# A change to a kernel

A Trainium2 kernel in raw Bass. Each change is traced through the code before it is run; then its result is given, and at the end why.

## The inputs

From the reference program:

~~~python
D_MODEL = 1024
BATCH = 1
SEQ = 512
DEPTH = 2
D_FF = 2816
MLSTM_HEADS = 4
MLSTM_HEAD_DIM = 64
MLSTM_WIDTH = MLSTM_HEADS * MLSTM_HEAD_DIM
MLSTM_CHUNK = 64
SSM_HEADS = 8
SSM_HEAD_DIM = 64
SSM_WIDTH = SSM_HEADS * SSM_HEAD_DIM
SSM_STATE = 128
SSM_GROUPS = 2
SSM_CONV = 4
SSM_CONV_DIM = SSM_WIDTH + 2 * SSM_GROUPS * SSM_STATE
SSM_CHUNK = 128
DIFF_HEADS = 4
DIFF_QK_DIM = 32
DIFF_V_DIM = 64
DIFF_WIDTH = DIFF_HEADS * DIFF_V_DIM
Q_BLOCK = 128
REL_BUCKETS = 32
REL_MAX_DIST = 128
D_MIX = MLSTM_WIDTH + SSM_WIDTH + DIFF_WIDTH
IN_SPLIT_SIZES = (MLSTM_WIDTH, MLSTM_WIDTH, MLSTM_WIDTH, MLSTM_WIDTH, MLSTM_HEADS, MLSTM_HEADS,
                  SSM_WIDTH, SSM_CONV_DIM, SSM_HEADS,
                  2 * DIFF_HEADS * DIFF_QK_DIM, 2 * DIFF_HEADS * DIFF_QK_DIM, DIFF_WIDTH)
D_IN = sum(IN_SPLIT_SIZES)
NORM_EPS = 1e-6
DEPTH_2 = 1
GRID_W = 64
CTX_LEN = 256
MIX_WIDTH = D_MODEL
DN_WIDTH = MIX_WIDTH // 2
DN_HEADS = 4
DN_HEAD_DIM = DN_WIDTH // DN_HEADS
def setup_inputs(seed=0):
    out = dict(first_inputs(seed))
    for name, value in second_inputs(seed + 1).items():
        if name != "x":
            out[name + "_2"] = value
    return out
def setup_inputs(seed=0):
    import zlib
    import numpy as np
    out = dict(_drawn_inputs(seed))
    spreads = {}
    factors = {'ssm_conv_b': 5.277,
     'ctx_2': 6.973,
     'c_ctx_2': 8.0,
     'b_mod_2': 8.0,
     'norm1_2': 8.0,
     'norm2_2': 8.0,
     'a_log_2': 3.73,
     'dn_norm_2': 8.0,
     'pool_scale_2': 4.297,
     'norm_f_2': 2.827}
    for name, (base, spread) in spreads.items():
        noise = np.random.default_rng([zlib.crc32(name.encode()), seed]).standard_normal(out[name].shape)
        drawn = base * np.exp(spread * noise) if base else spread * noise
        out[name] = __import__('jax').numpy.asarray(drawn.astype(out[name].dtype))
    for name, factor in factors.items():
        out[name] = (out[name] * factor).astype(out[name].dtype)
    return out
~~~

## The kernel

This version passes the check below. Parts that the changes do not touch are left out, as marked.

~~~python
import math
import numpy as np
import concourse.bass as bass
import concourse.mybir as mybir
from concourse.alu_op_type import AluOpType as ALU
F32 = mybir.dt.float32
FR = mybir.dt.float32r
U32 = mybir.dt.uint32
ACT = mybir.ActivationFunctionType
AX = mybir.AxisListType.X
T = 512
D = 1024
# ... lines 13 to 20 left out
SLOT = 2048
CONSTS = ["ident", "one", "b32", "GE", "GT", "LE", "LT", "NEGU", "I2"]
def const_arrays():
# ... lines 24 to 39 left out
    for g, w in enumerate((2, 4, 8, 16)):
# ... lines 41 to 47 left out
        cnt = ((hr - lr)[:, None] * (hc - lc)[None, :]).astype(np.float64).reshape(512)
        box[g] = (np.kron(R, C) - np.diag(cnt)).T
        inv[g] = 1.0 / cnt
    box = box.reshape(4, 4, 128, 512).transpose(0, 2, 1, 3).reshape(4, 128, 2048)
    return k, oh, neg.astype(np.float32), np.ascontiguousarray(box), np.tile(inv.reshape(1, 2048), (128, 1)).astype(np.float32)
COLS = [(f"{n}{l}", w) for l in range(2) for n, w in
        (("n1_", 8), ("nm_", 8), ("n2_", 8), ("cw_", 32), ("cb_", 8), ("qw_", 1), ("kw_", 1), ("yw_", 8))] + [
    ("norm1", 8), ("norm2", 8), ("cw2", 48), ("psc", 4), ("bmod", 48), ("normf", 8)]
ROWS = [(f"{n}{l}", w) for l in range(2) for n, w in
        (("gb_", 64), ("al_", 32), ("D_", 8), ("lam_", 128))] + [
    ("al2", 8), ("dtb2", 8), ("dn", 128)]
def offsets(spec):
    out, at = {}, 0
    for n, w in spec:
        out[n] = (at, w)
        at += w
    return out, at
class Count:
    def __init__(self, nc, name, k):
        self.sem, self.n, self.value, self.k = nc.alloc_semaphore(name), 0, {}, k
    def tick(self, key, by=1):
        self.n += by
        assert self.value.setdefault(key, self.n) == self.n, key
        return self.sem, by
    def at(self, key):
        return self.sem, (self.value.get(key, 1) if self.k.counting else self.value[key])
class Part:
    def __init__(self, count, name):
        self.count, self.name = count, name
    def tick(self, key, by=1):
        return self.count.tick((self.name, key), by)
    def at(self, key):
        return self.count.at((self.name, key))
class Eng:
    def __init__(self, h):
        self.h, self.seen = h, {}
    def wait_ge(self, *points):
        for sem, v in points:
            if self.seen.get(sem.name, 0) < v:
                self.seen[sem.name] = v
                self.h.wait_ge(sem, v)
class Quiet:
    def __getattr__(self, name):
        return lambda *a, **kw: self
class Ring:
    def __init__(self, k, name, slots, before=None):
        self.slots, self.count, self.released = slots, 0, {}
        self.landed = [k.count(f"{name}{i}") for i in range(len(slots))]
        self.before = before or {}
    def reserve(self, m):
        self.count += m
        return self.count - m
    def place(self, n):
        return n % len(self.slots)
    def last(self, n):
        return n - len(self.slots)
    def free(self, e, n):
        i = self.place(n)
        if n >= len(self.slots):
            for c, key in self.released.get(self.last(n), ()):
                e.wait_ge(c.at(key))
        else:
            for c, key in self.before.get(i, ()):
                e.wait_ge(c.at(key))
    def load(self, e, n, src, w=SLOT):
        i = self.place(n)
        self.free(e, n)
        e.h.dma_start(self.slots[i][:, 0:w], src).then_inc(*self.landed[i].tick(n, 16))
    def at(self, n):
        return self.landed[self.place(n)].at(n)
    def slot(self, n, w=SLOT):
        return self.slots[self.place(n)][:, 0:w]
# ... lines 120 to 126 stand in the diff
    def joined(self, k, a, b):
        a, b = self.slots[a], self.slots[b]
        at = [k.where[x[0].tensor.name] + x[0].offset for x in (a, b)]
        return len(a) == len(b) == 1 and at[0] + SLOT == at[1]
    def place(self, n):
        m = n - len(self.slots)
        return n if m < 0 else self.turns[m % len(self.turns)]
    def last(self, n):
        m = n - len(self.slots)
        return self.turns[m] if m < len(self.turns) else n - len(self.turns)
    def load(self, e, n, src):
        i, c = self.place(n), 0
        self.free(e, n)
        for part in self.slots[i]:
# ... lines 141 to 149 stand in the diff
            self.both[n + 1] = n
        else:
            self.load(e, n, src[:, 0:SLOT])
            self.load(e, n + 1, src[:, SLOT:2 * SLOT])
# ... lines 154 to 159 stand in the diff
            if a in self.wide:
                c += 4 * (n & 1)
                return self.wide[a][:, c * 512:c * 512 + 512]
        for part in self.slots[self.place(n)]:
            if c * 512 < part.shape[1]:
                return part[:, c * 512:c * 512 + 512]
            c -= part.shape[1] // 512
def mm(e, out, l, r, start=True, stop=True):
    return e.h.matmul(out, l, r, start=start, stop=stop)
def mm3(e, out, l, r, start, stop):
    mm(e, out, l[0], r[0], start, False)
    mm(e, out, l[0], r[1], False, False)
    return mm(e, out, l[1], r[0], False, stop)
def tt(e, out, a, b, op):
    return e.h.tensor_tensor(out, a, b, op)
def ts(e, out, a, s1, op0, s2=None, op1=None):
    if op1 is None:
        return e.h.tensor_scalar(out, a, s1, None, op0)
    return e.h.tensor_scalar(out, a, s1, s2, op0, op1)
def stt(e, out, a, s, b, op0, op1):
    return e.h.scalar_tensor_tensor(out, a, s, b, op0, op1)
def act(e, out, a, f, bias=0.0, scale=1.0, acc=None):
    if acc is not None:
        return e.h.activation(out, a, f, bias=bias, scale=scale, accum_out=acc)
    return e.h.activation(out, a, f, bias=bias, scale=scale)
def v3(ap, a):
    return ap.rearrange("p (a b) -> p a b", a=a)
def v4(ap, a, b):
    return ap.rearrange("p (a b c) -> p a b c", a=a, b=b)
class Space:
    def __init__(self, *regions):
        self.regions, self.used = regions, [0] * len(regions)
    def get(self, n):
        n = (n + 7) // 8 * 8
        for i, r in enumerate(self.regions):
            if self.used[i] + n <= r.shape[1]:
                self.used[i] += n
                return r[:, self.used[i] - n:self.used[i]]
        raise MemoryError(n)
class Kernel:
    def __init__(self, nc, A, out_x):
        self.nc, self.A, self.out_x, self.counting = nc, A, out_x, True
        self.counts, self.top, self.where, self.nbuf, self.unit_log = {}, 0, {}, 0, []
        self.NM = 53000 + SLOT
        self.memu = nc.alloc_sbuf_tensor_at("memu", [128, 192], U32, offset=MEM_AT + 4 * self.NM)
        self.bank = [nc.alloc_psum_tensor(f"ps{i}", [128, 512], F32) for i in range(8)]
        al = self.al
        self.ring = Ring(self, "w_landed", [al(SLOT) for _ in range(NSLOT)])
        self.kst = al(128 * len(CONSTS))
        self.K = {n: self.kst[:, i * 128:(i + 1) * 128] for i, n in enumerate(CONSTS)}
        self.CO = {n: i * 128 for i, n in enumerate(CONSTS)}
        self.sel = al(512)
        self.coff, cn = offsets(COLS)
        self.roff, rn = offsets(ROWS)
        self.cols, self.oms = al(cn), al(16)
        self.rowsf = al(max(rn, SLOT))
        self.rows = self.rowsf[:, 0:rn]
        self.MOD = v3(al(96), 48)
        self.A1, self.A2, self.Ac = al(8), al(8), al(8)
        self.ms, self.warm = al(8), al(8)
        self.sw = v3(self.fr(al(1024)), 32)
        self.swh, self.swl = self.sw[:, :, 0:16], self.sw[:, :, 16:32]
        self.xT = v3(al(4096), 8)
        self.hTf = al(4096)
        self.hT = v3(self.hTf, 8)
        self.rstd = al(512)
# ... lines 226 to 232 left out
        self.early = self.at(self.NM - SLOT, SLOT)
        self.base = self.top
        self.w_hi, self.w_lo, self.w_used = self.count("w_hi"), self.count("w_lo"), self.count("w_used")
# ... lines 236 to 240 left out
    def count(self, name):
        if name not in self.counts:
            self.counts[name] = Count(self.nc, name, self)
        return self.counts[name]
    def at(self, a, n, dt=F32):
        h = self.nc.alloc_sbuf_tensor_at(f"b{self.nbuf}", [128, n], dt, offset=MEM_AT + 4 * a)
        self.nbuf += 1
        self.where[h.name] = a
        return h[:, :]
    def al(self, n):
# ... lines 251 to 254 left out
        assert self.top <= self.NM - SLOT, (self.top, self.NM)
        return self.at(a, n)
    def reset(self, to=None):
        self.top = self.base if to is None else to
# ... lines 259 to 272 left out
class Stage:
    def __init__(self, k, kind, name):
        self.k, self.name = k, name
        self.P, self.S, self.V, self.G = (Part(k.count(f"{kind}_{n}"), name) for n in ("sums", "acts", "vecs", "pools"))
# ... lines 277 to 288 left out
    def __init__(self, kind, n, half, src, tag, nf=8):
        self.kind, self.n, self.half, self.src, self.tag, self.nf = kind, n, half, src, tag, nf
class Dense(Stage):
    after, presplit = None, False
# ... lines 293 to 296 left out
    def add(self, kind, src, w, tag, nf=8):
        n = self.k.ring.reserve(1)
# ... lines 299 to 314 left out
    def load_sp(self, e, i):
        it = self.items[i]
        if it.half == 0:
            self.k.ring.load(e, it.n, *it.src)
    def views(self, i):
        it, u = self.items[i], (self.g0 + i) % 3
        slot = self.k.ring.slot(it.n, it.src[1])
# ... lines 322 to 332 left out
    def split_act(self, e, i):
        hi, lo, src = self.views(i)
        e.wait_ge(self.k.ring.at(self.items[i].n))
# ... lines 336 to 341 left out
    def split_lo(self, e, i):
        hi, lo, src = self.views(i)
        e.wait_ge(self.S.at(("hi", i)))
        tt(e, lo, src, hi.bitcast(F32), ALU.subtract).then_inc(*self.lower(i).tick(("lo", i)))
        if self.items[i].half:
            self.k.ring.released[self.items[i].n] = [(self.lower(j), ("lo", j)) for j in (i - 1, i)]
# ... lines 348 to 353 left out
    def fm_pe(self, e, i, bank, n, src, ready, order=range(8)):
# ... lines 355 to 361 left out
    def tok_pe(self, e, i, bank, src, ready, tiles=(0, 1)):
        half = self.items[i].half
        w = [self.views(j) for j in (i - half, i - half + 1)]
        for t in [2 * half + j for j in tiles]:
            c = slice(t * 128, t * 128 + 128)
# ... lines 367 to 415 left out
    def scale_act(self, e, bank, n, dst, full=None):
# ... lines 417 to 424 left out
    def scale_dve(self, e, n, src, dst, scale_col, shift_col=None, full=None, behind=()):
# ... lines 426 to 471 left out
class Begin(Dense):
    def __init__(self, k):
        super().__init__(k, "begin", "start")
        self.items = []
        self.dma = {n: k.count(f"in_{n}") for n in ("cols", "k_const")}
        self.dx = [k.count(f"in_x{i}") for i in range(4)]
# ... lines 478 to 483 left out
        k, A, after = self.k, self.k.A, self.after
# ... lines 485 to 500 left out
        k, after = self.k, self.after
# ... lines 502 to 511 left out
class Modulation(Stage):
    def __init__(self, k, host):
# ... lines 514 to 519 left out
        self.dma = {n: k.count(f"in_{n}") for n in ("k_oh", "rel_bias", "k_neg", "smallw", "rows", "F_out", "bias", "crow")}
# ... lines 521 to 523 left out
    def after_item(self, n):
# ... lines 525 to 528 left out
        if 0 <= j < 12 and r < 4:
            if r % 2 == 0:
                self.load[2 * j + r // 2] = self.k.ring.reserve(1)
            out = out + [("mod", 4 * j + r)]
        return out
    def sp(self, e, name, i):
        k, A = self.k, self.k.A
        if name == "begin":
            for h in range(4):
                r = slice(32 * h, 32 * h + 32)
# ... lines 539 to 544 left out
        elif name == "mod" and i % 2 == 0:
            self.k.ring.load(e, self.load[i // 2], self.k.A["wmod"][i // 2])
    def pe(self, e, name, i):
        k, B = self.k, self.k.bank
        if name == "rel":
# ... lines 550 to 552 left out
            for h in range(4):
                r = slice(32 * h, 32 * h + 32)
# ... lines 555 to 570 left out
    def dve(self, e, name, i):
# ... lines 572 to 590 left out
        elif name == "mod":
            n = self.load[i // 2]
            w = k.ring.slot(n)[:, 1024 * (i % 2):1024 * (i % 2) + 1024]
            e.wait_ge(k.ring.at(n), self.V.at("silu"))
# ... lines 595 to 600 left out
            if i % 2:
                k.ring.released[n] = [(self.V, ("mod", i, 1 if i < 16 else 0))]
# ... lines 603 to 687 left out
class Delta(Stage):
    HALVES = (slice(0, 64), slice(64, 128))
    SETUP = ("soft", "beta", "decay", "cum", "first")
    NAMES = ("kk", "tr", "lev0", "lev1", "lev2", "lev3", "lev4", "lev5", "Tt", "Y", "Z", "off", "ex", "wu", "state")
    def __init__(self, k, name, nt, kT, Kt, Vt, qT, ab, O, groups, parts, al, host=None):
        super().__init__(k, "delta", name)
        self.ready, self.after = host is None, None
# ... lines 695 to 774 left out
    def cs(self, step, j):
        return slice(self.tile(step, j) * 128, self.tile(step, j) * 128 + 128)
    def half(self, j):
        return (0, 64) if j < 4 else (64, 0)
    def pe_step(self, e, name, r):
        k, P, S, V, G, K = self.k, self.P, self.S, self.V, self.G, self.k.K
        nt, n8 = self.nt, 8 * self.nt
        s, J = self.rounds[r]
        R = (slice(0, 64), slice(64, 128))
        if name == "cum":
# ... lines 785 to 789 left out
            for i in range(nt):
                for dr in range(2):
                    c = slice(8 * i + 4 * dr, 8 * i + 4 * dr + 4)
# ... lines 793 to 797 left out
        for j in J if name not in self.SETUP else ():
# ... lines 799 to 810 left out
            elif name == "kk":
                kh = self.kT[:, j % 4, self.cs(s, j)]
# ... lines 813 to 815 left out
                if self.qT is None:
                    p = mm(e, B[:, 0:128], kh, kh)
                else:
                    p = mm(e, v3(B[:, 0:256], 2), kh, self.qk[:, :, j % 4, self.cs(s, j)])
                p.then_inc(*P.tick((s, j, "kk")))
# ... lines 821 to 879 left out
    def pair_pe(self, e, lev, s, pair):
        P, S, V = self.P, self.S, self.V
        R = (slice(0, 64), slice(64, 128))
# ... lines 883 to 901 left out
    def act_step(self, e, name, r):
        k, P, S, V = self.k, self.P, self.S, self.V
# ... lines 904 to 928 left out
        for j in J if name not in self.SETUP else ():
# ... lines 930 to 934 left out
            elif name == "kk" and not self.ready:
# ... lines 936 to 965 left out
    def weights(self, e, r, j, part):
        K, s = self.k.K, self.rounds[r][0]
        if r:
            e.wait_ge(self.P.at((*self.old(r, j), "ex")))
        ts(e, self.XB[j % self.m], K["GT"] if j < 4 else K["LT"], self.sc(self.x, s, j), ALU.mult).then_inc(
            *part.tick((s, j, "XB")))
    def dve_step(self, e, name, r):
        k, P, S, V, G, K = self.k, self.P, self.S, self.V, self.G, self.k.K
# ... lines 974 to 1005 left out
        elif name == "first":
            e.wait_ge(V.at(("x", nt - 1)))
            for j in J:
                self.weights(e, 0, j, V)
        for j in J if name not in self.SETUP else ():
            q = j % self.m
            B = self.B[q]
            if name == "kk":
                e.wait_ge(P.at((s, j, "kk")), G.at((s, j, "mask")))
# ... lines 1015 to 1063 left out
        if name == "lev4" and r + 1 < len(self.rounds) and not self.ready:
            for j in self.rounds[r + 1][1]:
                self.weights(e, r + 1, j, V)
    def pool_step(self, e, name, r):
        k, S, G = self.k, self.S, self.G
        s, J = self.rounds[r]
        if name == "lev1" and r + 1 < len(self.rounds) and self.ready:
            for j in self.rounds[r + 1][1]:
                self.weights(e, r + 1, j, G)
# ... lines 1073 to 1097 left out
        elif name == "lev0" and self.ready and self.kept(s):
            for j in J:
                q, c = j % self.m, slice((j % 4) * 128, (j % 4) * 128 + 128)
# ... lines 1101 to 1107 left out
class Context(Conv):
    def __init__(self, k, host):
# ... lines 1110 to 1123 left out
        self.dma = k.count("in_ctx")
# ... lines 1125 to 1144 left out
        src, dst = (self.kT, self.Kt) if m < 2 else (self.vT, self.Vt)
# ... lines 1146 to 1151 left out
        k, P, S, V, B = self.k, self.P, self.S, self.V, self.k.bank
# ... lines 1153 to 1179 left out
        k, P, S, V, B = self.k, self.P, self.S, self.V, self.k.bank
# ... lines 1181 to 1199 left out
        k, P, S, V, B = self.k, self.P, self.S, self.V, self.k.bank
# ... lines 1201 to 1228 left out
class FFN(Dense):
    def __init__(self, k, idx, nm, guest=None):
# ... lines 1231 to 1243 left out
        for grp in range(4):
            nf = min(self.f0[grp + 1], NF) - self.f0[grp]
            for f in range(self.f0[grp], self.f0[grp] + nf, 2):
                g, u = k.ring.reserve(1), k.ring.reserve(1)
                for h in range(2):
                    self.put(Item("fm", g, h, (k.A["wg"][idx, f // 2], SLOT), ("gate", f + h)))
                    self.put(Item("fm", u, h, (k.A["wu"][idx, f // 2], SLOT), ("up", f + h)))
            for d in range(0, 8, 2):
                n = k.ring.reserve(1)
# ... lines 1253 to 1259 left out
    def put(self, item):
# ... lines 1261 to 1263 left out
        for name, j in self.guest.after_item(len(self.mine) - 1) if self.guest else ():
            if name == "item":
                if j % 2 == 0:
                    self.guest.n = self.k.ring.reserve(1)
                self.guest.at_item.append(len(self.items))
                self.items.append(Item("fm", self.guest.n, j % 2, (self.k.A["win2"][2 + j // 2], SLOT), ("item", j)))
# ... lines 1270 to 1287 left out
    def place(self, i):
        return self.mine.index(i)
    def bank(self, i):
        return self.k.bank[self.place(i) % 4]
    def read(self, i):
        tag = self.items[i].tag
        return self.V.at(tag if tag[0] == "down" else ({"gate": "g", "up": "both"}[tag[0]], tag[1]))
    def group(self, f):
        return min((f + self.shift) // 6, 3)
    def steps(self):
        yield from self.first()
        late = 3 if self.before.name == "start" else 1
        for i in range(len(self.items)):
            if i or late < 3:
                yield from self.ahead(i)
            yield "sum", i
            if i == late - 1:
                yield "norm", 0
                for j in range(late):
                    yield "read", j
            elif i >= late:
# ... lines 1309 to 1321 left out
    def pe(self, e):
        k, P, S, V = self.k, self.P, self.S, self.V
        for name, i in self.steps():
# ... lines 1325 to 1330 left out
            elif name == "sum":
# ... lines 1332 to 1336 left out
                n = self.place(i)
# ... lines 1338 to 1353 left out
    def act(self, e):
        k, P, S, V = self.k, self.P, self.S, self.V
        self.enter(e)
        for name, i in self.steps():
# ... lines 1358 to 1370 left out
            elif name == "read" and tag[0] == "up":
# ... lines 1372 to 1378 left out
                e.wait_ge(V.at(("both", f)))
# ... lines 1380 to 1388 left out
    def dve(self, e):
        k, P, S, V = self.k, self.P, self.S, self.V
        self.enter(e)
        for name, i in self.steps():
# ... lines 1393 to 1411 left out
            elif name == "read" and tag[0] == "up":
# ... lines 1413 to 1419 left out
                tt(e, t, t, self.bank(i)[:, :], ALU.mult).then_inc(*V.tick(("both", f)))
# ... lines 1421 to 1433 left out
class Mixer(Dense):
# ... lines 1435 to 1438 left out
    def __init__(self, k, l):
# ... lines 1440 to 1471 left out
        self.both = [v3(cut(2112, 260), 4), v3(cut(2624, 260), 4)]
# ... lines 1473 to 1486 left out
        for kind, name, first, n in (("fm", "xbc", 2, 4), ("fm", "qk", 0, 2), ("tok", "V1", 8, 1), ("fm", "dqk", 6, 2),
                                     ("tok", "dv", 12, 1), ("tok", "z", 10, 2), ("tok", "mo", 9, 1)):
            for i in range(n):
                self.add(kind, win[first + i], SLOT, (name, i))
        self.np = len(self.items)
        for blk in range(4):
            self.add("fm", k.A["wout"][l, blk], SLOT, ("out", blk))
# ... lines 1494 to 1597 left out
    def steps(self):
# ... lines 1599 to 1601 left out
        for i in range(self.np):
            late = self.items[i].kind == "tok" and self.items[i].half
            if not late and i not in (2, 22, 24):
                yield from self.ahead(i)
            if i > 19:
                for m in range(3):
                    yield ("third", (i, m)) if m < 2 else ("sum", i)
                    if m == 2 and late and i < 25:
# ... lines 1610 to 1621 left out
            if late:
# ... lines 1623 to 1664 left out
    def put(self, i):
# ... lines 1666 to 1669 left out
        t = slice(2 * half, 2 * half + 2)
# ... lines 1671 to 1693 left out
    def pe(self, e):
        k, P, S, V, G, K, B = self.k, self.P, self.S, self.V, self.G, self.k.K, self.k.bank
        for name, i in self.steps():
# ... lines 1697 to 1770 left out
            elif name == "mA":
                h, r0 = i, (i % 2) * 64
                qh, kh = self.qk[r0:r0 + 64, h // 2, :], self.qk[r0:r0 + 64, 2 + h // 2, :]
# ... lines 1774 to 1780 left out
                for s in range(4):
                    c = slice(s * 128, s * 128 + 128)
                    p = mm(e, B[2 + h % 2][:, c], kh[:, c], qh[:, c])
# ... lines 1784 to 1794 left out
            elif name == "mS":
                e.wait_ge(S.at(("mK", 1)), V.at("Vw"))
                for h in range(4):
                    g, r = h // 2, slice((h % 2) * 64, (h % 2) * 64 + 64)
# ... lines 1799 to 1802 left out
            elif name == "mI":
                e.wait_ge(V.at(("C", 2, 1)))
                for q in range(2):
                    r = slice(q * 64, q * 64 + 64)
# ... lines 1807 to 1811 left out
            elif name == "mB":
                h = i
                if h:
                    e.wait_ge(V.at(("both", h - 1)), V.at(("dmean", h - 1)))
# ... lines 1816 to 1849 left out
            elif name == "sA":
                h, g = i, i // 4
                if h % 4 == 0:
                    e.wait_ge(V.at(("xbc", 6 + g)), V.at(("skip", 3)) if h else S.at(("xs", 3)))
                    for s in range(4):
                        c = slice(3 + s * 128, 131 + s * 128)
# ... lines 1856 to 1860 left out
            elif name == "sB":
# ... lines 1862 to 1865 left out
                for t in range(4):
                    c = slice(t * 128, t * 128 + 128)
# ... lines 1868 to 1877 left out
            elif name == "sS":
                e.wait_ge(V.at(("X2", i)), V.at(("inter", 0, 3)) if i else S.at(("bT", 1)))
                for s in range(3):
                    p = mm(e, self.wide(s), self.BT[:, i, s * 128:s * 128 + 128], self.X2[:, s, :])
                p.then_inc(*P.tick(("sS", i)))
            elif name == "sI":
                e.wait_ge(V.at(("S", i, 3)), V.at(("xbc", 6 + i)))
                for t in range(1, 4):
                    p = mm(e, self.wide(t - 1), self.xbc[:, 6 + i, 3 + t * 128:131 + t * 128], self.St[:, t - 1, :])
# ... lines 1887 to 1900 left out
    def wide(self, s):
# ... lines 1902 to 1906 left out
    def third_pe(self, e, i, m):
# ... lines 1908 to 1912 left out
        for n in range(cut[m], cut[m + 1]):
# ... lines 1914 to 1917 left out
            at = slice((2 * half + t) * 128, (2 * half + t) * 128 + 128)
# ... lines 1919 to 1923 left out
        k, P, S, V, B = self.k, self.P, self.S, self.V, self.k.bank
# ... lines 1925 to 1957 left out
        P, S, V, B = self.P, self.S, self.V, self.k.bank
# ... lines 1959 to 1976 left out
        P, S, V, B = self.P, self.S, self.V, self.k.bank
# ... lines 1978 to 1997 left out
    def act(self, e):
        k, P, S, V, G, B = self.k, self.P, self.S, self.V, self.G, self.k.bank
        self.enter(e)
        for name, i in self.steps():
# ... lines 2002 to 2020 left out
            elif name == "sum" and i < self.np:
# ... lines 2022 to 2040 left out
                else:
# ... lines 2042 to 2045 left out
                    if it.tag[0] == "z":
                        e.wait_ge(V.at(("both", 3)))
# ... lines 2048 to 2097 left out
            elif name == "mB":
                o = self.both[i % 2]
                e.wait_ge(V.at(("both", i)))
# ... lines 2101 to 2123 left out
            elif name == "sA":
# ... lines 2125 to 2128 left out
                for s in range(4):
                    c = slice(s * 128, s * 128 + 128)
# ... lines 2131 to 2172 left out
    def dve(self, e):
        k, P, S, V, K, B, G = self.k, self.P, self.S, self.V, self.k.K, self.k.bank, self.G
        self.enter(e)
        for name, i in self.steps():
# ... lines 2177 to 2239 left out
            elif name == "mref":
# ... lines 2241 to 2249 left out
                for q in range(2):
                    r = slice(64 * q, 64 * q + 64)
# ... lines 2252 to 2273 left out
            elif name == "mB":
                h = i
                o, den = self.both[h % 2], self.den[h % 2][:, 0:4].unsqueeze(2)
# ... lines 2277 to 2279 left out
                tt(e, o, v3(B[6][:, 0:260], 4), self.mI[:, h % 2, h // 2, :, :], ALU.add).then_inc(*V.tick(("both", h)))
# ... lines 2281 to 2305 left out
            elif name == "sA":
# ... lines 2307 to 2319 left out
                for s in range(4):
                    c = slice(s * 128, s * 128 + 128)
# ... lines 2322 to 2331 left out
            elif name == "sS":
                e.wait_ge(P.at(("sS", i)), S.at("wexp"))
                e.h.tensor_copy(self.St[:, 0, :], self.wide(0)).then_inc(*V.tick(("S", i, 1)))
                for t in (1, 2):
# ... lines 2336 to 2339 left out
                    tt(e, new, self.wide(t), new, ALU.add).then_inc(*V.tick(("S", i, t + 1)))
            elif name == "sI":
                e.wait_ge(P.at(("sI", i)), S.at("wexp"))
                for t in range(1, 4):
                    s = self.St[:, t - 1, :]
                    tt(e, v3(s, 4), v3(self.wide(t - 1), 4), self.per_head(self.eL, t, i), ALU.mult).then_inc(
# ... lines 2346 to 2474 left out
        k, P, S, V, B = self.k, self.P, self.S, self.V, self.k.bank
# ... lines 2476 to 2498 left out
class Mixer2(Conv):
    def __init__(self, k):
# ... lines 2501 to 2522 left out
        self.dma, self.dma_inv = k.count("in_poolw"), k.count("in_inv")
        self.items = []
        w = k.A["win2"]
        for blk, kind in ((0, "fm"), (1, "fm"), (6, "gate"), (2, "fm"), (3, "fm"), (7, "gate"), (4, "fm"), (5, "fm"),
                          (8, "ut"), (9, "ut")):
            self.add("fm" if kind == "fm" else "tok", w[blk], SLOT, (kind, blk))
        self.number()
        self.last_gate = max(i for i, it in enumerate(self.items) if it.tag[0] == "gate")
        self.nbox = k.ring.reserve(4)
        self.bx = [v3(k.fr(k.ring.slot(self.nbox + g)), 4) for g in range(4)]
        self.ends = [(self.V, "O"), (self.S, ("mT", 3)), (self.P, ("pool", 3))]
    def sp(self, e):
        for i in range(len(self.items)):
            self.load_sp(e, i)
        for g in range(4):
            self.k.ring.load(e, self.nbox + g, self.k.A["k_box"][g])
# ... lines 2539 to 2589 left out
    def tok_pe(self, e, i, bank, src, ready):
        half = self.items[i].half
        for a in range(2):
# ... lines 2593 to 2595 left out
            for t in range(2):
                c = slice((2 * half + t) * 128, (2 * half + t) * 128 + 128)
# ... lines 2598 to 2610 left out
    def reach(self, g, t):
        w = 2 << g
        return slice(64 * max(0, 2 * t - w // 2 + 1), 64 * min(8, 2 * t + 2 + w // 2))
    def box_pe(self, e, g, bank, bx):
        wide = sorted(range(4), key=lambda t: self.reach(g, t).start - self.reach(g, t).stop)
        for part in (self.uhi4, self.ulo4):
            for t in wide:
                first = part is self.uhi4 and t == wide[0]
                c = slice(0, 512) if first else self.reach(g, t)
                p = mm(e, bank[:, c], part[:, t, g, :], bx[:, t, c], first, part is self.ulo4 and t == wide[3])
        return p
    def cut(self, i):
        _, blk, half = self.items[i].tag
        return slice(2 * half, 2 * half + 2), slice(2 * (blk % 2), 2 * (blk % 2) + 2)
    def box_act(self, e, g):
        e.wait_ge(self.k.ring.at(self.nbox + g))
        e.h.copy(self.bx[g], v3(self.k.ring.slot(self.nbox + g), 4)).then_inc(*self.S.tick(("bx", g)))
    def turn(self, m):
        t = m % 4
        src, dst = (self.kT, self.Kt) if m < 4 else (self.vT, self.Vt)
        return [src[:, i, t * 128:t * 128 + 128] for i in range(4)], dst[:, t, :]
    def pe(self, e):
        k, P, S, V, B = self.k, self.P, self.S, self.V, self.k.bank
        self.enter(e)
        for name, i in self.steps():
# ... lines 2636 to 2678 left out
            elif name == "box":
# ... lines 2680 to 2687 left out
                k.ring.released[n] = [(P, ("box", i))] + (self.delta.ends if i >= 2 else [])
# ... lines 2689 to 2707 left out
        k, P, S, V, B = self.k, self.P, self.S, self.V, self.k.bank
# ... lines 2709 to 2755 left out
        k, P, S, V, B = self.k, self.P, self.S, self.V, self.k.bank
# ... lines 2757 to 2813 left out
class MixerOut(Dense):
    def __init__(self, k, m, delta):
# ... lines 2816 to 2818 left out
        at = k.where[m.O.tensor.name]
# ... lines 2820 to 2823 left out
        self.dma = k.count("in_router")
# ... lines 2825 to 2831 left out
        for blk in range(4):
            self.add("fm", k.A["wout2"][0, blk], SLOT, ("out", blk))
# ... lines 2834 to 2848 left out
    def during(self, r, name):
        if r < 3:
            return {"ex": [("gate", 0)] if r == 0 else [], "wu": [("hi", r)], "state": [("lo", r)]}.get(name, [])
        return {"kk": [("square", 1)], "tr": [("square", 2)], "lev0": [("root", 1)], "lev5": [("scale", 1), ("pool", 0)],
# ... lines 2853 to 2863 left out
    def rooted(self, t):
        return slice(4, 12) if t == 1 else slice(4 * t, 4 * t + 4)
# ... lines 2866 to 2876 left out
    def scale_piece(self, e, t):
        e.wait_ge(self.S.at(("root", 1 if t == 2 else t)), self.G.at(("gate", t)))
        for c in range(4 * t, 4 * t + 4):
            h = slice(128 * (c % 4), 128 * (c % 4) + 128)
# ... lines 2881 to 2922 left out
        k, P, S, V, B = self.k, self.P, self.S, self.V, self.k.bank
# ... lines 2924 to 2950 left out
        k, P, S, V, B = self.k, self.P, self.S, self.V, self.k.bank
# ... lines 2952 to 2970 left out
        k, P, S, V, B = self.k, self.P, self.S, self.V, self.k.bank
# ... lines 2972 to 2996 left out
class Experts(Dense):
    def __init__(self, k, m):
        super().__init__(k, "exp", "exp")
        al = k.al
        at = k.where[k.units.tensor.name]
        htf = k.at(at, 4096)
        self.ht, self.out = v3(htf, 4), v3(htf, 4)
        k.reset(at + 4096)
        self.lg, self.mx = v3(al(64), 4), v3(al(4), 4)
        self.ex = [al(512), al(512)]
        self.wk = [x[0:32, 0:256] for x in self.ex]
        self.vals, self.vT, self.ixf, self.idxf, self.iot = al(64), al(8), al(8), al(64), al(512)
        self.later, self.first_won, self.far, self.best = al(8)[:, 0:1], al(8), al(16), al(8)
        self.rev, self.ms = al(128), al(16)
        assert k.top <= at + 6144
        k.reset(k.where[m.qkf.tensor.name])
        self.xe, self.xeT = al(1024), v3(al(1024), 8)
        later_a = al(2048)
        assert k.top <= k.where[m.gate.tensor.name]
        k.reset(k.where[m.gate.tensor.name])
        yef = al(2048)
        self.yhi, self.ylo = k.fr(yef[:, 0:1024]), k.fr(yef[:, 1024:2048])
        assert k.top <= k.where[m.O.tensor.name]
        k.reset(k.where[m.O.tensor.name])
        self.hid, self.hidT = al(1024), v3(al(1024), 8)
        later_b = al(2048)
        assert k.top <= k.where[m.utf.tensor.name]
        self.oh = [k.fr(x) for x in k.two]
        self.xt = [self.xe, later_a[:, 0:1024], later_b[:, 0:1024], later_b[:, 1024:2048]]
        self.rows = [later_a[:, 1024:1536], later_a[:, 1536:2048], k.two[0], self.iot]
        half = lambda a: [a[:, 0:SLOT], a[:, SLOT:2 * SLOT]]
        span = lambda a, n, skip=0: k.at(k.where[a.tensor.name] + skip, n)
        worn = span(m.poolw, SLOT)
        tables, states = span(k.kst, 1536, 256), span(k.ctxS, 1024)
        inner = span(m.O, SLOT)
        self.slots = [[a] for a in (*half(k.low), m.utf, m.rawf[:, 0:SLOT])] + [
            [tables, states[:, 512:1024]], [k.rowsf[:, 0:SLOT]], [inner], [span(k.sw, 1024), k.rstd, states[:, 0:512]]] + [
            [a] for a in (*k.ring.slots, k.b4f, worn, *half(k.hTf), yef, later_a, *half(htf), later_b, k.early)]
        self.idx, self.ixT = k.memu[:, 0:64], k.memu[:, 64:72]
        self.dma = {n: k.count(f"d_{n}") for n in ("h",)}
        self.gat = [k.count(f"gather{i}") for i in range(8)]
        self.ring = Once(k, "e_landed", self.slots, (6, 7, 16, 17, 20, 21),
                         ((0, 1), (2, 3), (4, 5), (8, 9), (10, 11), (12, 13), (14, 15), (18, 19)))
        assert sorted(self.ring.wide) == [0, 2, 8, 10, 14, 18]
        self.stored = [k.count(f"out_x{i}") for i in range(4)]
    def weights(self, n):
        pr, m, kh = n // 24, n % 24 // 4, n % 4 // 2
        w, half = [("eg", 0), ("eu", 0), ("eg", 1), ("eu", 1), ("ed", 0), ("ed", 1)][m]
        return self.k.A[w][4 * pr + 2 * half + kh]
    def load_first(self, e, n):
        x = n % 2
        self.ring.load(e, n, self.weights(n)[:, x * SLOT:x * SLOT + SLOT])
    def sp(self, e):
        k = self.k
        before, S = self.ring.before, self.S
        for i in (0, 1, 2, 3, 4, 12, 13):
            before[i] = self.delta.ends
        before[5] = [(self.before.G, ("gate", 3))]
        before[16] = [(self.before.V, ("normed", 15))]
        for i in range(4):
            old = [n for n in range(k.ring.count - 4, k.ring.count) if n % 4 == i][0]
            before[8 + i] = k.ring.released.get(old, ())
        before[14] = before[15] = before[17] = [(self.before.P, ("sum", 7))]
        before[7] = [(self.V, "logits")]
        before[6] = before[20] = [(self.P, ("ht", 7))]
        before[18] = before[19] = [(self.dma["h"], 3)]
        for n in (21, 0, 1, 2, 3, 4, 5, 12, 13, 16, 8, 9, 10, 11, 14, 15, 17, 7):
            self.load_first(e, n)
        for i in range(4):
            e.wait_ge(S.at(("ht", 2 * i + 1)))
# ... lines 3067 to 3074 stand in the diff
        for c in self.stored:
# ... lines 3076 to 3091 stand in the diff
            p = self.k.tr(e, self.k.bank[6 + h][:, c * 128:c * 128 + 128], src[:, kk * 128:kk * 128 + 128])
        p.then_inc(*self.P.tick((name, pr, h)))
    def xT_pe(self, e, pr):
        e.wait_ge(self.gat[pr].at(0))
        for h in range(2):
            if pr:
                e.wait_ge((self.S if h else self.V).at(("hidT", pr - 1, h)))
            self.tr_pe(e, "xT", pr, h, self.xe)
    def y_pe(self, e, pr):
        P, V = self.P, self.V
        for c in range(8):
            e.wait_ge(V.at(("ye", pr, 1)), V.at(("oh", pr)))
            if c >= 4:
                e.wait_ge(V.at(("y", pr, c - 4)))
            elif c >= 2:
                e.wait_ge(V.at(("xT", pr + 1, c - 2)))
            b, f = self.k.bank[4 + c % 4], slice(c * 128, c * 128 + 128)
            mm(e, b[:, :], self.yhi[:, f], self.oh[pr % 2], True, False)
            mm(e, b[:, :], self.ylo[:, f], self.oh[pr % 2], False, True).then_inc(*P.tick(("y", pr, c)))
    def row_pe(self, e, j):
        k = self.k
        e.wait_ge(self.V.at(("y", 6, 4 + j)))
        for c in range(4):
            n = 4 * (j % 2) + c
            f = k.MOD[:, 40 + n, 0:1] if j < 2 else k.col("normf", n)
            p = mm(e, k.bank[4 + j][:, c * 128:c * 128 + 128], f.to_broadcast([128, 128]), k.K["ident"])
        p.then_inc(*self.P.tick(("row", j)))
    def xtbank(self, i):
        return self.k.bank[(6, 7, 4, 5)[i]]
    def xt_pe(self, e, h):
        for i in range(4):
            e.wait_ge(self.V.at(("y", 6, 7)), self.S.at(("xt", 0, i) if h else ("row", (2, 3, 0, 1)[i])))
            for c in range(4):
                p = self.k.tr(e, self.xtbank(i)[:, c * 128:c * 128 + 128], self.k.xT[:, 4 * h + c, i * 128:i * 128 + 128])
            p.then_inc(*self.P.tick(("xt", h, i)))
    def zbank(self, h, i):
        return self.k.bank[i if h == 0 else (6, 7, 4, 5)[i]]
    def z_pe(self, e, h):
        S, V = self.S, self.V
        for y in (self.yhi, self.ylo):
            for i in range(4):
                if y is self.yhi:
                    e.wait_ge(S.at(("yhi", h)))
                    e.wait_ge(V.at(("hid", 7, i // 2)) if h == 0 else (V.at(("hidT", 7, 0)), S.at(("hidT", 7, 1)), V.at(("t", 0)),
                                                                      V.at(("t", 1)))[i])
                else:
                    e.wait_ge(V.at(("ylo", h)))
                p = mm(e, self.zbank(h, i)[:, :], self.oh[1][:, i * 128:i * 128 + 128], y[:, h * 512:h * 512 + 512],
                       y is self.yhi, y is self.ylo)
                if y is self.ylo:
                    p.then_inc(*self.P.tick(("z", h, i)))
    def pe(self, e):
        k, P, S, V, B = self.k, self.P, self.S, self.V, self.k.bank
        self.enter(e)
        for t in range(4):
            p = mm(e, B[7][:, t:t + 1], k.nacc[:, t * 128:t * 128 + 128], k.K["one"][:, 0:1])
        p.then_inc(*P.tick("norm"))
        for m in range(8):
            if m == 3:
                e.wait_ge(V.at("aff"))
                for t in range(2):
                    p = k.tr(e, B[2][0:32, t * 128:t * 128 + 128], self.lg[:, 2 * t:2 * t + 2, :].rearrange("p a b -> p (a b)"))
                p.then_inc(*P.tick("aff"))
            self.ht_pe(e, m)
        e.wait_ge(V.at("wk"), V.at("rev"))
        for src, rev, b, name in ((self.vals, self.rev[:, 64:128], 0, "vT"), (self.idxf, self.rev[:, 0:64], 2, "ixT")):
# ... lines 3158 to 3165 left out
        for pr in range(8):
# ... lines 3167 to 3212 left out
        k, P, S, V, B = self.k, self.P, self.S, self.V, self.k.bank
# ... lines 3214 to 3224 left out
        for pr in range(8):
# ... lines 3226 to 3285 left out
    def final_dve(self, e):
        P, S, V, B = self.P, self.S, self.V, self.k.bank
        for h in range(2):
            cs, t = slice(h * 512, h * 512 + 512), self.ex[h]
# ... lines 3290 to 3315 left out
        P, V = self.P, self.V
# ... lines 3317 to 3330 left out
    def dve(self, e):
        k, P, S, V, B, lg, mx = self.k, self.P, self.S, self.V, self.k.bank, self.lg, self.mx
# ... lines 3333 to 3378 left out
        tt(e, self.ixf, B[2][:, 0:8], self.far[:, 8:16], ALU.subtract).then_inc(*V.tick("apart"))
        e.wait_ge(V.at("won"), V.at("apart"))
# ... lines 3381 to 3388 left out
        for pr in range(8):
# ... lines 3390 to 3405 left out
            for h in range(2):
                cs = slice(h * 512, h * 512 + 512)
# ... lines 3408 to 3412 left out
        k, P, V, G = self.k, self.P, self.V, self.G
# ... lines 3414 to 3421 left out
        for pr in range(8):
# ... lines 3423 to 3428 left out
def build(nc, A, out_x):
# ... lines 3430 to 3443 left out
    n = k.ring.count
    space = Space(m.utf, m.rawf, *(k.ring.slots[i % 4] for i in (n + 2, n + 3)))
# ... lines 3446 to 3448 left out
    d.after = MixerOut(k, m, d)
# ... lines 3450 to 3452 left out
        b.before = a
        if a.name[:3] in ("sta", "ffn", "mix") and b.name[:3] in ("ffn", "mix") and a.name != "mixb":
            a.after, b.presplit = b, True
        if a.name[:3] == "ffn":
            a.pre_next = b.name[:3] == "ffn" or b.name in ("mix0", "mix1")
    def sync(h):
        e = Eng(h)
        for s in stages:
            for _ in s.sp(e) or ():
                pass
    def scalar(h):
        e = Eng(h)
        for s in stages:
            for _ in s.act(e):
                pass
    def vector(h):
        e = Eng(h)
        for s in stages:
            for _ in s.dve(e):
                pass
    def gpsimd(h):
        e = Eng(h)
        for s in stages:
            for _ in s.pool(e) or ():
                pass
    def tensor(h):
        e = Eng(h)
        for s in stages:
            for _ in s.pe(e):
                pass
    for f in (tensor, vector, scalar, gpsimd, sync):
        f(Quiet())
    for c in k.counts.values():
        c.n = 0
    k.counting = False
    with nc.Block() as block:
        block.sync(sync)
        block.scalar(scalar)
        block.vector(vector)
        block.gpsimd(gpsimd)
        block.tensor(tensor)
def lay_out(i):
    f = lambda a: np.asarray(a)
    o = {}
    def blocks(w, nk, nc_):
        K_, N = w.shape
        a = w.reshape(K_ // (128 * nk), nk, 128, N // nc_, nc_).transpose(3, 0, 2, 1, 4)
        return a.reshape(-1, 128, nk * nc_)
    pairs = [("ffn1", 0), ("ffn2", 0), ("ffn1", 1), ("ffn2", 1)]
    o["wg"] = np.stack([blocks(f(i[n + "_w_gate"])[l], 8, 256) for n, l in pairs])
    o["wu"] = np.stack([blocks(f(i[n + "_w_up"])[l], 8, 256) for n, l in pairs])
    two = lambda a: a.reshape(4, 2, 128, -1).transpose(0, 2, 1, 3).reshape(4, 128, -1)
    for j, (n, l) in enumerate(pairs):
        cut = [0, 768, 1536, 2304, FF] if j == 0 else [0, 512, 1280, 2048, FF]
        for g in range(4):
            rows_ = f(i[n + "_w_down"])[l, cut[g]:cut[g + 1]]
            o[f"wd{j}_{g}"] = two(blocks(rows_, rows_.shape[0] // 128, 128))
    w = f(i["w_in"])
    fm = np.concatenate([w[:, :, 0:512], w[:, :, 1544:2568], w[:, :, 2576:3088], w[:, :, 512:1024],
                         w[:, :, 1032:1544], w[:, :, 3088:3344]], 2)
    o["win"] = np.stack([blocks(fm[l], 8, 256) for l in range(2)])
    o["wout"] = np.stack([blocks(f(i["w_out"])[l], 8, 256) for l in range(2)])
    w2 = f(i["w_in_2"])[0]
    o["win2"] = blocks(np.concatenate([w2[:, 0:1536], w2[:, 1552:2576]], 1), 8, 256)
    o["wout2"] = blocks(f(i["w_out_2"])[0], 8, 256)[None]
    o["wmod"] = f(i["w_mod_2"])[0].T.reshape(24, 2, 128, 1024).transpose(0, 2, 1, 3).reshape(24, 128, 2048)
# ... lines 3519 to 3525 stand in the diff
    o["poolw"] = f(i["pool_w_2"])[0].transpose(1, 0, 2).reshape(128, 512)
    c8 = lambda a: a.reshape(-1, 128).T
    cols, rows = {}, {}
    for l in range(2):
        cols[f"n1_{l}"] = c8(f(i["ffn1_norm_w"])[l])
        cols[f"nm_{l}"] = c8(f(i["mix_norm_w"])[l])
        cols[f"n2_{l}"] = c8(f(i["ffn2_norm_w"])[l])
        cols[f"cw_{l}"] = f(i["ssm_conv_w"])[l].reshape(4, 8, 128).transpose(2, 1, 0).reshape(128, 32)
        cols[f"cb_{l}"] = c8(f(i["ssm_conv_b"])[l])
        cols[f"qw_{l}"] = np.tile(f(i["diff_q_norm_w"])[l].reshape(64), 2)[:, None]
        cols[f"kw_{l}"] = np.tile(f(i["diff_k_norm_w"])[l].reshape(64), 2)[:, None]
        gb = np.concatenate([f(i["mlstm_gate_bias"])[l].reshape(8), f(i["ssm_dt_bias"])[l]])
        rows[f"gb_{l}"] = np.tile(gb, 4)
        rows[f"al_{l}"] = np.tile(f(i["ssm_A_log"])[l], 4)
        rows[f"D_{l}"] = f(i["ssm_D"])[l]
        yw = [f(i["mlstm_norm_w"])[l], f(i["ssm_norm_w"])[l], np.tile(f(i["diff_subln_w"])[l], 4)]
        cols[f"yw_{l}"] = c8(np.concatenate(yw))
        rows[f"lam_{l}"] = f(i["diff_lambda"])[l].reshape(128)
    cols["norm1"] = c8(f(i["norm1_2"])[0])
    cols["norm2"] = c8(f(i["norm2_2"])[0])
    cols["normf"] = c8(f(i["norm_f_2"]))
    cols["cw2"] = f(i["conv_w_2"])[0].reshape(4, 12, 128).transpose(2, 1, 0).reshape(128, 48)
    cols["psc"] = c8(f(i["pool_scale_2"])[0])
    cols["bmod"] = c8(f(i["b_mod_2"])[0])
    rows["al2"] = f(i["a_log_2"])[0].reshape(8)
    rows["dtb2"] = f(i["dt_bias_2"])[0].reshape(8)
    rows["dn"] = f(i["dn_norm_2"])[0]
    o["cols"] = np.concatenate([cols[n] for n, _ in COLS], 1)
    o["rows"] = np.tile(np.concatenate([rows[n] for n, _ in ROWS])[None], (128, 1))
    o["rel_bias"] = f(i["rel_bias"])
    o["xt"] = k8(f(i["x"])[0].T)
    o["ctxt"] = k8(f(i["ctx_2"])[0].T)
    o["k_const"], o["k_oh"], o["k_neg"], o["k_box"], o["k_inv"] = const_arrays()
    return {n: np.ascontiguousarray(a) for n, a in o.items()}
def kernel(**inputs):
    import concourse.bacc as _bacc
    from concourse.bass_utils import run_bass_kernel_spmd as _run
    nc = _bacc.Bacc("TRN2", target_bir_lowering=False, num_devices=1, dynamic_dma_scratch_size=SCRATCH)
    arrays = {"in_" + n: a for n, a in lay_out(inputs).items()}
    A = {n[3:]: nc.dram_tensor(n, a.shape, mybir.dt.from_np(a.dtype), kind="ExternalInput").ap()
         for n, a in arrays.items()}
    out = nc.dram_tensor("out_x", (T, D), F32, kind="ExternalOutput").ap()
    build(nc, A, out)
    r = _run(nc, [arrays], core_ids=[0])
    return r.results[0]["out_x"].reshape(1, T, D)
~~~

## The check

Each version is built for the chip and then run in the instruction-level simulator with its race detector on. The run must end, and the outputs must be finite and agree with the reference within bounds. A version can fail by a data race, a semaphore race, a deadlock, NaN or inf, wrong values, a read of memory that it has not written, or a refusal by the build. The simulator fills memory that was never written with NaN and refuses most reads of bytes that still belong to an earlier tile. The race detector takes semaphore waits and drains, with what follows from them, as order. Queue order serves between TensorE's matmuls and transposes, except in the row-tile case below; on another engine it does not order a compute instruction's write after an earlier compute instruction's read, whatever the distance. It also counts as data races, when nothing orders them, two engines on one PSUM bank and 32-partition quadrant, reads included; two matmuls from different row tiles of one tiling mode into one bank and quadrant; and two Pool instructions in which different Q7 cores both read or both write the same 16 partitions, the cores being counted from each operand's start partition. A wait on an engine's compute instruction covers its earlier compute instructions. Most reads of SBUF or PSUM bytes last written under another tensor's name are refused, padding included.

## Change 1, to the kernel above

~~~diff
--- before.py
+++ after.py
@@ -120,7 +120,8 @@
 class Once(Ring):
     def __init__(self, k, name, slots, once, pairs):
         super().__init__(k, name, slots)
-        self.both = {}
+        self.both, self.apart = {}, {}
+        self.late = [k.count(f"{name}_late{i}") for i in range(2)]
         self.wide = {a: k.at(k.where[slots[a][0].tensor.name] + slots[a][0].offset, 2 * SLOT) for a, b in pairs if self.joined(k, a, b)}
         self.turns = [i for p in pairs for i in p]
         assert sorted(self.turns + list(once)) == list(range(len(slots)))
@@ -141,9 +142,9 @@
             w = part.shape[1]
             e.h.dma_start(part, src[:, c:c + w]).then_inc(*self.landed[i].tick(n if c + w == SLOT else (n, c), 16))
             c += w
-    def load_two(self, e, n, src):
+    def load_two(self, e, n, src, whole=True):
         i = self.place(n)
-        if n >= len(self.slots) and i in self.wide:
+        if n >= len(self.slots) and i in self.wide and whole:
             self.free(e, n)
             self.free(e, n + 1)
             e.h.dma_start(self.wide[i], src).then_inc(*self.landed[i].tick(n, 16))
@@ -154,6 +155,19 @@
     def at(self, n):
         n = self.both.get(n, n)
         return self.landed[self.place(n)].at(n)
+    def load_four(self, e, n, src):
+        for c in range(4):
+            if c % 2 == 0:
+                self.free(e, n + c // 2)
+            to = self.landed[self.place(n + c // 2)] if c % 2 == 0 else self.late[c // 2]
+            self.apart[n, c] = to
+            e.h.dma_start(self.half_slot(n, c), src[:, 1024 * c:1024 * c + 1024]).then_inc(*to.tick(n + c // 2, 16))
+    def half_slot(self, n, c):
+        return self.wide[self.place(n)][:, 1024 * c:1024 * c + 1024]
+    def piece_at(self, n, c):
+        if (n, c) in self.apart:
+            return self.apart[n, c].at(n + c // 2)
+        return self.at(n + c // 2)
     def chunk(self, n, c):
         if n >= len(self.slots):
             a = self.place(n & ~1)
@@ -3067,8 +3081,9 @@
             e.h.dma_start(k.hd.ap()[i * 128:i * 128 + 128, :], self.ht[:, i, :]).then_inc(*self.dma["h"].tick(i, 16))
         for n in (20, 6, 18, 19):
             self.load_first(e, n)
-        for n in range(len(self.slots), 192, 2):
-            self.ring.load_two(e, n, self.weights(n))
+        for n in range(len(self.slots), 190, 2):
+            self.ring.load_two(e, n, self.weights(n), n > len(self.slots))
+        self.ring.load_four(e, 190, self.weights(190))
         for i in range(4):
             e.wait_ge(self.S.at(("out", i)), self.V.at(("out", i)))
             e.h.dma_start(k.out_x[i * 128:(i + 1) * 128, :], self.out[:, i, :]).then_inc(*self.stored[i].tick(0, 16))
@@ -3076,16 +3091,20 @@
             e.wait_ge(c.at(0))
         yield
     def wide_pe(self, e, pr, m, bank, src, halves=(0, 1)):
+        P = self.P
         for kh in halves:
             n = 24 * pr + 4 * m + 2 * kh
-            e.wait_ge(self.ring.at(n), self.ring.at(n + 1))
             for c in range(4):
                 kk = kh * 4 + c
+                e.wait_ge(self.ring.piece_at(n, c))
                 for x in range(2):
-                    p = mm(e, bank[64 * x:64 * x + 64, :], src[:, kk, 64 * x:64 * x + 64], self.ring.chunk(n + x, c), kk == 0, kk == 7)
-            p.then_inc(*self.P.tick(("w", pr, m, kh)))
-            for x in range(2):
-                self.ring.released[n + x] = [(self.P, ("w", pr, m, kh))]
+                    p = mm(e, bank[64 * x:64 * x + 64, :], src[:, kk, 64 * x:64 * x + 64],
+                           self.ring.chunk(n + c // 2, 2 * (c % 2) + x), kk == 0, kk == 7)
+                if c == 1:
+                    p.then_inc(*P.tick(("front", pr, m, kh)))
+            p.then_inc(*P.tick(("w", pr, m, kh)))
+            self.ring.released[n] = [(P, ("front", pr, m, kh))]
+            self.ring.released[n + 1] = [(P, ("w", pr, m, kh))]
     def tr_pe(self, e, name, pr, h, src):
         for c in range(4):
             kk = 4 * h + c
@@ -3519,7 +3538,7 @@
     o["crow"] = np.tile(np.concatenate([f(i["c_2"])[0].reshape(-1), f(i["c_ctx_2"]).reshape(-1)])[None], (128, 1))
     for n, k in (("eg", "w_gate_2"), ("eu", "w_up_2"), ("ed", "w_down_2")):
         w = f(i[k])[0]
-        o[n] = w.reshape(8, 2, 2, 4, 128, 2, 512).transpose(0, 5, 2, 4, 1, 3, 6).reshape(32, 128, 4096)
+        o[n] = w.reshape(8, 2, 2, 4, 128, 2, 512).transpose(0, 5, 2, 4, 3, 1, 6).reshape(32, 128, 4096)
     k8 = lambda a: a.reshape(8, 128, -1).transpose(1, 0, 2).reshape(128, -1)
     sm = [np.concatenate([w_[:, 1024:1032], w_[:, 2568:2576]], 1) for w_ in f(i["w_in"])]
     o["smallw"] = np.concatenate([k8(sm[0]), k8(sm[1]), k8(w2[:, 1536:1552]), k8(f(i["w_router_2"])[0])], 1)
~~~

### Trace

1. The diff, hunk by hunk.
- `Once.__init__`: adds the dict `apart` and two semaphores, `e_landed_late0` and `e_landed_late1`.
- `load_two`: new flag `whole`; false forces two single loads.
- New `load_four`, `half_slot`, `piece_at`: four DMAs of 1024 columns into `wide[place(n)]`, ticking `landed[...]` or `late[...]`.
- `Experts.sp`: `load_two` for n = 22..188, split at n = 22; `load_four` at n = 190.
- `wide_pe`: a wait per c, a new chunk index, a new `front` tick on P, separate releases for n and n+1.
- `lay_out`: axes 1 and 3 swap in `eg`, `eu`, `ed`.

2. Slot count. `self.slots` holds 4 + 4 + (4 ring slots, `b4f`, `worn`, 2, `yef`, `later_a`, 2, `later_b`, `early`) = 4 + 4 + 14 = 22. This agrees with 6 `once` slots plus 16 in `turns`. `turns` = 0,1,2,3,4,5,8,9,10,11,12,13,14,15,18,19, and `wide` has keys 0, 2, 8, 10, 14, 18. Pairs (4,5) and (12,13) stay split.

3. Layout. The reshape gives axes (pr 8, x 2, kh 2, c 4, p 128, half 2, col 512). The leading index stays (pr, half, kh), matching `4 * pr + 2 * half + kh`. The old row was (x, c, col): slot n+x, chunk c. The new row is (c, x, col), so block (c, x) starts at column 1024c + 512x. Slot n holds columns 0..2047 (c = 0, 1), slot n+1 holds c = 2, 3. Inside its slot the block is chunk 2(c%2) + x, which is what `chunk(n + c // 2, 2 * (c % 2) + x)` asks for.

4. Do all paths of `chunk` give those columns?
- Wide path: `c += 4 * (n & 1)`. For c = 3, x = 1 the slot is n+1, chunk 3 + 4 = 7, column 3584 = 1024·3 + 512. For c = 1, x = 0: chunk 2, column 1024.
- Parts path: `load` lays `src[:, c:c + w]` part after part, with widths that are multiples of 512 (1536+512; 1024+512+512), and `chunk` walks the same parts. `load_first` takes `weights(n)[:, x * SLOT:...]` with x = n % 2, the same halves.
- `weights(n)` and `weights(n+1)` give the same array for even n, since `n % 4 // 2` and `n % 24 // 4` agree.
Every matmul gets the expert x and K-chunk kk it had before. The body of `pe` at lines 3167 to 3212 is left out; the printed `chunk` calls are in `wide_pe` only.

5. PSUM order. The loop remains c outside, x inside, with the same outputs `bank[64 * x:64 * x + 64, :]` and the same `kk == 0`, `kk == 7` flags. The two groups sit in partitions 0..63 and 64..127, different quadrants, and nothing in their sequence moved.

6. Waits for n < 22. `piece_at(n, c)` falls to `at(n + c // 2)`; `both` has no entry there, so c = 0, 1 wait on `landed[n]`, c = 2, 3 on `landed[n+1]`. Each matmul reads exactly the slot it waited on. For multi-part slots the key `n` is ticked by the last part, so its value counts all parts (32 for slot 4, 48 for slot 7).

7. The `front` release. At c = 1, `p` is the x = 1 matmul, the last reader of slot n (c = 0, 1 only). At c = 3, `p` gets the `w` tick; a different instruction, so no matmul carries two increments. The Trainium skill, "TensorE: Matmul & The Clock Gate", states that matmuls complete in program order, so `front` covers the four reads of slot n. Is anything that looks up `("w", pr, m, kh)` shifted by the added ticks? Values come from `self.value[key]`, filled in the counting pass in the order tensor, vector, scalar, gpsimd, sync; both passes tick alike, and P gains 96 counts.

8. n = 22, `whole` false. `place(22)` = 0, `place(23)` = 1. `load` calls `free(22)`, `last(22)` = 0, waiting on `("front", 0, 0, 0)`; the write goes to `slots[0]`, and `landed[0]` goes 16 to 32. `free(23)` waits on `("w", 0, 0, 0)`, and `landed[1]` goes 16 to 32. PE waits 32 on each, with `both[23]` unset. Can 32 be met by a mix? The first 16 on `landed[0]` was waited for by PE before the matmul that gave `front`, and the first 16 on `landed[1]` before the matmul that gave `w`, so only the second DMA can supply the rest.

9. Which name does PE read at n = 22? `chunk` with n ≥ 22 finds `a` = 0 in `wide` and returns `self.wide[0][:, ...]`. That tensor is made by `k.at(...)`, which names it `f"b{self.nbuf}"` with a fresh number. The slots are `half(k.low)`, views of the tensor `k.low`, a different name over the same bytes. Who writes those bytes under the name `wide[0]` before this read?
- n = 0, 1: `load_first` writes `part` of `self.slots[i]`, name of `k.low`.
- n = 22, 23 before the change: `dma_start(self.wide[i], src)`, the name that `chunk` reads.
- n = 22, 23 after the change: `n > len(self.slots)` is 22 > 22, false, so `self.load` writes `part` again, under the name of `k.low`.
The first write to `wide[0]` is now at n = 38. `chunk` has no matching condition: the diff shows `if n >= len(self.slots): a = self.place(n & ~1)` unchanged, followed by `if a in self.wide`. So at pr = 0, m = 5, kh = 1 (n = 20 + 2 = 22), the matmul c = 0, x = 0 reads `wide[0][:, 0:512]`, whose bytes were last written under another tensor's name. The check refuses such a read. It happens on every schedule, although the bytes hold the right weights.

10. Middle trips. n = 24: wide DMA after `free(24)`, `free(25)`, `both[25]` = 24, and all four c wait on the same `landed[2]` value. n = 26: place 4, split, read through parts. n = 38: `last(38)` = 22 and `last(39)` = 23, so the wide write waits for `front` and `w` of n = 22. Writer and reader names agree on these trips.

11. n = 190. m = 168, 168 % 16 = 8, `turns[8]` = 10, in `wide`; `place(191)` = 11. c = 0 frees 174 and ticks `landed[10]` key 190; c = 1 ticks `late[0]` key 190; c = 2 frees 175 and ticks `landed[11]` key 191; c = 3 ticks `late[1]` key 191. c = 1 and c = 3 are issued behind the frees on the same sequencer. Each piece has its own semaphore, as the Trainium skill, "DMA: Bandwidth & Descriptors", asks for DMAs in flight together. `apart` is filled in the counting pass, so PE in the real pass waits per piece; piece c covers columns 1024c..1024c+1023, which are chunks 2c and 2c+1. `landed[11]` stood at 16 from n = 11, long consumed, and reaches 32. Writes and reads both use `wide[10]`.

12. Resources. No SBUF is added. Two more semaphores are allocated; the total cannot be formed from the printed lines.

13. Deadlock. SP waits on `front` and `w` of trips that PE completes using earlier loads only, and the releases come no later than before.

14. Weighing. Indexing, releases and semaphore values close. One fault is certain: step 9, where slots 0 and 1 are filled under the `k.low` name at n = 22, 23 and read under `wide[0]` in the first expert pair. Nothing changed fails earlier on the printed lines. The forecast is a refused read of bytes that still belong to another tensor.

Verdict before the run: it reads memory that it has not written, or goes out of bounds (chance of passing: 6 in 100).

### Result

The version read memory that it had not written, or went out of bounds.

~~~text
RuntimeError: Attempt to read data for sbuf tensor b379_429 (id: 386) accessed memory that's potentially conflicting with
  - b24_74 (line 260, 
~~~

## Trying a fix

Step 9 found this fault: `b379_429` (id 386) would be `wide[0]` and `b24_74`, likely allocated through left-out line 260, would be `k.low`; the message is cut after "line 260". The repair makes `chunk` follow the name that `load_two` wrote, keeping the split at n = 22.

~~~diff
--- before.py
+++ after.py
@@ -121,5 +121,5 @@
     def __init__(self, k, name, slots, once, pairs):
         super().__init__(k, name, slots)
-        self.both, self.apart = {}, {}
+        self.both, self.apart, self.single = {}, {}, set()
         self.late = [k.count(f"{name}_late{i}") for i in range(2)]
         self.wide = {a: k.at(k.where[slots[a][0].tensor.name] + slots[a][0].offset, 2 * SLOT) for a, b in pairs if self.joined(k, a, b)}
@@ -151,4 +151,5 @@
             self.both[n + 1] = n
         else:
+            self.single.add(n)
             self.load(e, n, src[:, 0:SLOT])
             self.load(e, n + 1, src[:, SLOT:2 * SLOT])
@@ -170,5 +171,5 @@
         return self.at(n + c // 2)
     def chunk(self, n, c):
-        if n >= len(self.slots):
+        if n >= len(self.slots) and (n & ~1) not in self.single:
             a = self.place(n & ~1)
             if a in self.wide:
~~~

The counting pass fills `single` before the real matmuls are built, so n = 22 and 23 read `slots[0]` and `slots[1]` under the names just written. Chunks 0 to 3 fit each 2048-column part. Later wide trips and `load_four` at 190 keep matching names, and no count changes. The remaining risk is a fault at n = 190 or in left-out callers that the early stop hid; the traced waits make it small. Chance of passing: 88 in 100.

The patched version passed the check.

The run confirms that `chunk` now reads n = 22 and 23 under the name written there; it was not run on a chip. The patch only quiets the check: bytes, addresses, waits and DMAs are those of the failing version, which already read the right weights. It gives up nothing of the change. `single` also records trips at places 4 and 12, which are not in `wide`, so `chunk` reads them as before. The try was wrong to call line 260 left out. The message numbers the lines of the changed file, where the diff's first three hunks have added 14 lines, so its line 260 is line 246 of the printed kernel: `h = self.nc.alloc_sbuf_tensor_at(...)` in `at`. Every tensor made through `at` is allocated there, so the line number does not tell which tensor `b24_74` is; that it is `k.low` is inferred from the code.

## Why change 1 failed

The rule that decides the case comes from the check as stated: most reads of bytes last written under another tensor's name are refused, this matmul's operand among them.

The kernel before the change had the same `chunk`, protected by `e.h.dma_start(self.wide[i], src)` at n = 22, which wrote the name that `chunk` reads.

By the code, the failing version's matmuls wait for the two single loads and read the right weights: only the checker objects (chip not run).

The trace in hindsight. Step 9 decided it: it compared the name written at n = 22, 23 with the name that `chunk` returns, and the patched version, which changes only the name read there, bears it out.

Step 9 took `k.low` as a separate tensor although its allocation is left out; the message shows two names without saying which tensors they are. Step 4 rested on the left-out body of `pe`, and step 12 left the semaphore total open. The patched version keeps the layout, `front`, `load_four` and both `late` semaphores, and it passed, so nothing in steps 3 to 8 and 10 to 13 hid a second fault that the simulator reports.

To carry over. When a change alters which branch a loader takes for a buffer that is allocated under two names over the same bytes, check, for each index whose branch changes, that the name it writes is the name the reader's view function returns for that index.
